# A change to a kernel

A Trainium2 kernel in raw Bass. Each change is traced through the code before it is run; then its result is given, and at the end why.

## The inputs

From the reference program:

~~~python
D_MODEL = 1024
BATCH = 1
SEQ = 512
DEPTH = 1
D_FF = 2816
A_WIDTH = 512
A_GROUPS = 8
A_GROUP_DIM = A_WIDTH // A_GROUPS
CHUNK = 128
B_HEADS = 8
B_QK_DIM = 64
B_V_DIM = 2 * B_QK_DIM
B_WIDTH = B_HEADS * B_V_DIM
ROPE_THETA = 500000.0
ROT_DIM = B_QK_DIM // 4
Q_BLOCK = 128
NORM_EPS = 1e-6
LN_EPS = 1e-5
COL_SIZES = (D_MODEL, D_MODEL, 2 * A_WIDTH,
             B_HEADS * 2 * B_QK_DIM, B_HEADS * 2 * B_QK_DIM, B_WIDTH)
IN_COLS = sum(COL_SIZES)
COL_SPLITS = tuple(int(c) for c in np.cumsum(COL_SIZES)[:-1])
_first_inputs = first_inputs
_narrow_inputs = first_inputs
D_SSM = 512
SSM_GROUP = 16
N_SSM_GROUPS = D_SSM // SSM_GROUP
SSM_STATE = 64
D_ATTN = D_MODEL - D_SSM
HEAD_DIM = 64
N_Q_HEADS = D_ATTN // HEAD_DIM
N_KV_HEADS = 2
Q_PER_KV = N_Q_HEADS // N_KV_HEADS
KV_DIM = N_KV_HEADS * HEAD_DIM
D_IN = D_SSM + D_ATTN + 2 * KV_DIM
WINDOW = 128
BLOCK = 128
N_BUCKETS = 32
MAX_DISTANCE = 128
CONV_WIDTH = 3
N_MOD = 6
EPS = 1e-6
NEG_INF = -1e30
def setup_inputs(seed=0):
    out = dict(first_inputs(seed))
    for name, value in second_inputs(seed + 1).items():
        if name != "x":
            out[name + "_2"] = value
    return out
def setup_inputs(seed=0):
    import zlib
    import numpy as np
    out = dict(_drawn_inputs(seed))
    spreads = {}
    factors = {'a_ln_gain': 4.415,
     'a_ln_bias': 4.485,
     'b_lambda_q1': 53.12,
     'norm1_w_2': 4.799,
     'lam_re_2': 64.0,
     'lam_im_2': 38.496,
     'log_dt_2': 45.56,
     'ssm_b_re_2': 48.976,
     'ssm_b_im_2': 52.64,
     'ssm_c_re_2': 53.52,
     'ssm_c_im_2': 51.296,
     'b_glu_2': 8.0,
     'q_norm_w_2': 8.0,
     'k_norm_w_2': 8.0,
     'sinks_2': 189.535,
     'out_norm_ssm_2': 6.604,
     'out_norm_attn_2': 6.439,
     'norm2_w_2': 4.353,
     'conv_b_2': 8.0}
    for name, (base, spread) in spreads.items():
        noise = np.random.default_rng([zlib.crc32(name.encode()), seed]).standard_normal(out[name].shape)
        drawn = base * np.exp(spread * noise) if base else spread * noise
        out[name] = jnp.asarray(drawn.astype(out[name].dtype))
    for name, factor in factors.items():
        out[name] = (out[name] * factor).astype(out[name].dtype)
    return out
~~~

## The kernel

This version passes the check below. Parts that the changes do not touch are left out, as marked.

~~~python
import itertools
import math
from contextlib import ExitStack
import numpy as np
import concourse.bass as bass
from concourse import mybir
F32 = mybir.dt.float32
F32R = mybir.dt.float32r
BF16 = mybir.dt.bfloat16
I32 = mybir.dt.int32
ALU = mybir.AluOpType
ACT = mybir.ActivationFunctionType
AX = mybir.AxisListType
P = 128
T = 512
TB = T // P
D = 1024
KD = D // P
FF = 2816
KF = FF // P
# ... lines 21 to 23 left out
QK = 64
# ... lines 25 to 28 left out
NS = 16
SG = 16
WIN = 128
NQ = 8
NKV = 2
# ... lines 34 to 36 left out
PC = 256
# ... lines 38 to 42 left out
MOD_SLOTS = 4
MOD_STEPS = KD + 2
CHUNK = 8
NC = T // CHUNK
NPOW = CHUNK + 1
QUAD = NS // 4
# ... lines 49 to 53 left out
MOD_AT = {"ffn1": 0, "ffn2": BESIDE_STEPS}
# ... lines 55 to 73 left out
ROWS = {}
# ... lines 75 to 93 left out
def build(nc, inp, rel_onehot, out):
    def col_major(w):
        return w.rearrange("l (k p) n -> p (l k) n", p=P)
    rot_dram = nc.dram_tensor("rotations", (P, 2, NS * NC), F32).ap()
    wb_dram = nc.dram_tensor("chunk_inputs", (P, NS, 2, 2, P // 2), F32).ap()
# ... lines 99 to 102 left out
    with ExitStack() as ctx:
# ... lines 104 to 106 left out
        def S(name):
            if name not in sems:
                sems[name] = ctx.enter_context(nc.semaphore(name))
            return sems[name]
        B = [ctx.enter_context(nc.psum_tensor(f"bank{i}", [P, T], F32)) for i in range(8)]
# ... lines 112 to 115 left out
        tmp = sb("tmp", [P, 6, T])
        rstd = sb("rstd", [P, T])
        ident = sb("ident", [P, P])
# ... lines 119 to 123 left out
        stat = sb("stat", [P, 96])
# ... lines 125 to 136 left out
        def col(name, i):
            t, a, _ = ROWS[name]
# ... lines 139 to 142 left out
        def col_at(name, i, off=0):
            t, a, _ = ROWS[name]
# ... lines 145 to 154 left out
        h_hi, h_lo, tz, ca_out = overlay(
# ... lines 156 to 176 left out
        vg, u_g, ya_hi, ya_lo, qT, kT, vtok, ga, gb, aT, m_hi, m_lo, yb_hi, yb_lo, ln_g, ln_b, wsT, ws_in, bs, qk_raw0, qk_raw1 = overlay(
# ... lines 178 to 182 left out
            (4, "gb", [P, KD, T], F32), (0, "aT", [P, 2, T], F32),
            (12, "m_hi", [P, KD, T], F32R), (36, "m_lo", [P, KD, T], F32R), (20, "yb_hi", [P, KD, T], F32R), (28, "yb_lo", [P, KD, T], F32R),
            (12, "ln_g", [P, A_W], F32), (13, "ln_b", [P, A_W], F32),
            (28, "wsT", [P, A_G, P], F32), (30, "ws_in", [P, A_G, P], F32), (32, "bs", [P, 4, P], F32),
# ... lines 187 to 198 stand in the diff
            (32, "pT", [P, 2, 2, T], F32), (36, "prob", [P, 2, 4, 2 * P], F32),
            (12, "z_hi", [P, 4, T], F32R), (24, "z_lo", [P, 4, T], F32R), (4, "yat_sq", [P, 4, T], F32),
        )
        pw = powers[:, 0:2 * NS * NPOW].rearrange("p (w s d) -> p w s d", w=2, s=NS)
        mags = powers[:, 2 * NS * NPOW:3 * NS * NPOW].rearrange("p (s d) -> p s d", s=NS)
        rot_t = powers[:, 3 * NS * NPOW:3 * NS * NPOW + NPOW + NC]
        pw_back = powers_back[:, 0:2 * NS * CHUNK].rearrange("p (w s d) -> p w s d", w=2, s=NS)
        skip = powers_back[:, 2 * NS * CHUNK:].rearrange("p (s h) -> p s h", s=NS)
# ... lines 207 to 218 stand in the diff
            return B[5 if name == "ps" else 7]
        def sw_cols(first, u):
            return stat[:, first + 4 * (u % 2):first + 4 * (u % 2) + 4]
        sb("shared_area", [P, 2 * KF * T])
        def used(n, quarters=4):
            return 4 * n + quarters
        def panel(buf, n, k, c):
            return buf[n % 2][:, :k * c].rearrange("p (k c) -> p k c", k=k)
        X_OF = {"start": ("x_turned", 1), "ffn1": ("ffn1_x", 5), "mixer": ("mixer_x", 1), "ffn2": ("ffn2_x", 5),
                "mix2": ("mix2_x", 1), "ffn3": ("ffn3_x", 5)}
        NORM_PARTS = {"n1": (KD, KD), "nm": (KD, 2), "n2": (KD, 2), "p1": (KD, 2), "ps": (4, 4), "pa": (4, 4), "p2": (KD, 2)}
        NORMS = list(NORM_PARTS)
        NORM, NORM_SQ, NORM_SUM = {}, {}, {}
# ... lines 232 to 241 left out
        def wait_x(eng, stage, k):
            name, first = X_OF[stage]
            eng.wait_ge(S(name), first + k)
# ... lines 245 to 251 left out
            return B[t % 4]
        MIX = BASE["mixer"]
        MIX2 = BASE["mix2"]
# ... lines 255 to 261 stand in the diff
        BEFORE = {name: (part[0], part[3]) for name, part in BEFORE.items()}
        W_IN_COL = {"v_gm": 2 * D + A_W, "qk0": 2 * D + 2 * A_W, "qk1": 2 * D + 2 * A_W + T, "qk2": 3 * D + 2 * A_W,
                    "qk3": 3 * D + 2 * A_W + T, "v0": 4 * D + 2 * A_W, "v1": 4 * D + 2 * A_W + T}
# ... lines 265 to 280 left out
        def o_of(h):
            return qT[:, h, :].rearrange("p (b n) -> p b n", b=TB)
# ... lines 283 to 288 stand in the diff
            param, _, tap = name.partition(":")
            source = inp[param][0, int(tap)] if tap else (inp[param][0] if inp[param].shape[0] == 1 else inp[param])
            if len(source.shape) == 1:
# ... lines 292 to 297 left out
            eng.dma_start(rows[at:at + n, tile, :], source).then_inc(S("rows_landed"), 16)
        block = ctx.enter_context(nc.Block())
        @block.sync
        def _(sp):
            def load(n, source, k, c):
                if isinstance(n, int):
                    if n >= 2:
                        sp.wait_ge(S("w_split"), n - 1)
# ... lines 306 to 326 left out
            def load_ffn(name, gate, up, gate_col, up_col, down):
                base = BASE[name]
                gate_v, up_v, down_v = col_major(gate), col_major(up), col_major(down)
                first = 0
                if base == 0:
                    load(0, gate_v[:, :, gate_col:gate_col + PC], KD, PC)
                    load(1, up_v[:, :, up_col:up_col + PC], KD, PC)
                    first = 1
# ... lines 335 to 344 left out
            def load_tokens(name, w, at):
                base = PART[name][0]
                for half in range(2):
                    load(base + half, w[:, 4 * half:4 * half + 4, at:at + T], 4, T)
            def load_features(name, w, at, first=0, end=None):
                base, panels, _ = PART[name]
                for i in range(first, end or panels):
                    load(base + i, w[:, :, at + i * PC:at + (i + 1) * PC], KD, PC)
            x_v = inp["x"].rearrange("o (b p) d -> p (o b) d", p=P)
            for q in range(D // PC):
                sp.dma_start(x_in[:, :, q * PC:(q + 1) * PC], x_v[:, :, q * PC:(q + 1) * PC]).then_inc(S(f"x_landed{q}"), 16)
            load_ffn("ffn1", inp["ffn1_w_gate"], inp["ffn1_w_up"], 0, 0, inp["ffn1_w_down"])
            w_in = col_major(inp["w_in"])
# ... lines 358 to 362 left out
            for i in range(2):
                load(PART["a_proj"][0] + i, col_major(inp["a_w_proj"])[:, :, i * T:(i + 1) * T], 4, T)
            load_features("g_b", w_in, D)
            load_features("b_proj", col_major(inp["b_w_proj"]), 0)
# ... lines 367 to 386 stand in the diff
                for half in range(2):
                    sp.wait_ge(S(f"out_turned{half}"), b + 1)
                sp.dma_start(out_v[:, b, :], x_in[:, b, :]).then_inc(S("out_stored"), 16)
            sp.wait_ge(S("out_stored"), 16 * TB)
        @block.gpsimd
        def _(pool):
# ... lines 393 to 405 left out
            def beside(name, behind=None):
                first = MOD_AT[name]
                groups = sum(end - start for start, end, mods, _ in PHASES[name] if mods)
                with pool.Fori(0, groups) as i:
                    for k in range(KD):
                        pool.wait_ge(S("mod_step"), i * MOD_STEPS + (first * MOD_STEPS + k + 1))
                        pool.dma_start(mod_raw[:, k % MOD_SLOTS, :], wm[:, k, bass.ds(i * T + first * T, T)])\
                            .then_inc(S(f"mod_landed{k % MOD_SLOTS}"), 16)
                    if behind:
                        behind(i)
            def split(n):
                pool.wait_ge(S("w_hi_done"), n + 1)
                s = n % 2
                pool.tensor_tensor(w_lo[s][:], w_raw[s][:], w_hi[s][:].bitcast(F32), ALU.subtract).then_inc(S("w_split"), 1)
# ... lines 420 to 429 left out
            def norm(name, before):
                tiles, direct = NORM_PARTS[name]
                for k in range(tiles - direct):
                    wait_x(pool, before, k)
                    done(pool.tensor_tensor(tmp[:, min(k, 1), :], x[:, k, :], x[:, k, :], ALU.mult))
                    if k:
                        ins = pool.tensor_tensor(tmp[:, 0, :], tmp[:, 0, :], tmp[:, 1, :], ALU.add)
# ... lines 437 to 470 left out
            for t in range(2):
                for a in range(CHUNK):
                    late, b = divmod(a, TB)
# ... lines 474 to 481 left out
        def _(act):
# ... lines 483 to 495 left out
            def norm_squares(name, tiles, ready, between={}):
                count, direct = NORM_PARTS[name]
                for d in range(direct):
                    if d in between:
                        split(between[d])
                    ready(act, count - direct + d)
                    if d >= 2:
                        act.wait_ge(S("norm_summed"), NORM_SUM[name] + d - 1)
                    act.activation(tmp[:, 2 + d % 2, :], tiles[:, count - direct + d, :], ACT.Square).then_inc(S("norm_sq"), 1)
            def norm_root(name, width=D):
                act.wait_ge(S("norm_summed"), sums_of(name))
                act.activation(rstd[:], sum_bank(name)[:], ACT.Abs_reciprocal_sqrt, scale=1.0 / width, bias=eps_col).then_inc(S("norm_root"), 1)
# ... lines 508 to 515 left out
            def norm(name, tiles, ready, shift=None, panel=None, between={}):
                norm_squares(name, tiles, ready, between)
                norm_root(name)
                split(panel)
                norm_cast(name, shift=shift)
# ... lines 521 to 599 left out
            def tokens(name, evacuate):
                n = PART[name][0]
                split(n + 2)
                for b in range(TB):
                    if b == TB - 1:
                        split(n + 3)
                    act.wait_ge(S("pe_done"), used(n + 1, b + 1))
                    evacuate(b)
# ... lines 608 to 655 left out
            def beside(u):
                for name, t in beside_done(u):
# ... lines 658 to 661 left out
                    if name != "a_proj":
                        act.wait_ge(S("pe_done"), used(n + i, 2 * per + 2))
                        dst, out = {"g_a": (ga, "g_a_out"), "g_b": (gb, "g_b_out")}[name]
# ... lines 665 to 682 left out
            def o_out(u):
# ... lines 684 to 702 left out
            for h in range(HEADS):
                act.wait_ge(S("yb_h"), h + 1)
                act.copy(yb_hi[:, h, :], tmp[:, h % 4, :]).then_inc(S("yb_hi_out"), 1)
# ... lines 706 to 714 left out
            def m_hi_out(t):
                act.wait_ge(S("m_h"), t + 1)
                act.copy(m_hi[:, t, :], tmp[:, t % 4, :]).then_inc(S("m_hi_out"), 1)
            parts("b_proj", m_hi_out)
            parts("w_out")
            norm("n2", x, lambda eng, k: wait_x(eng, "mixer", k), panel=BASE["ffn2"] + 1)
            swiglu("ffn2")
# ... lines 722 to 763 stand in the diff
                act.wait_ge(S("sw_max"), u + 1)
                for h in range(4):
                    p = prob[:, u % 2, h, lo:]
                    act.activation(p, p, ACT.Exp, bias=sw_cols(48, u)[:, h:h + 1], accum_out=sw_cols(56, u)[:, h:h + 1]).then_inc(S("sw_exp"), 1)
                act.activation(sw_cols(64, u), sw_cols(64, u), ACT.Exp).then_inc(S("sw_exp"), 1)
            def sw_turned(u):
                if u >= 2:
                    act.wait_ge(S("sw_pv"), u - 1)
                for i, kb in enumerate(SW_BLOCKS[u]):
                    act.wait_ge(S("sw_t"), SW_BEFORE[u] + i + 1)
                    act.copy(pT[:, u % 2, kb, :], B[2 * (u % 2) + kb][:]).then_inc(S("sw_t_out"), 1)
            def sw_out(u):
                b, n = SW_UNITS[u]
                act.wait_ge(S("sw_pv"), u + 1)
                o = B[7][:].rearrange("p (j two q) -> p j two q", j=2, two=2)
                for half in range(2):
                    rows_of = slice(64 * half, 64 * half + 64)
                    act.copy(yat[rows_of, 2 * n:2 * n + 2, b * P:(b + 1) * P], o[rows_of, :, half, :]).then_inc(S("sw_out"), 1)
            def s5_gelu(tiles):
                for t in tiles:
                    act.wait_ge(S("y_t"), t + 1)
                    act.activation(ys[:, t, :].rearrange("p (c t) -> p t c", t=CHUNK), turned_bank(t)[:].rearrange("p (t c) -> p t c", t=CHUNK),
                                   ACT.Gelu_apprx_tanh).then_inc(S("z_out"), 1)
                for t in tiles:
                    act.wait_ge(S("z_out"), t + 1)
                    act.copy(z_hi[:, t, :], ys[:, t, :]).then_inc(S("z_hi_out"), 1)
            def gates(tiles):
# ... lines 791 to 817 stand in the diff
                act.activation(yat_sq[:, k, :], yat[:, k, :], ACT.Square).then_inc(S("yat_squared"), 1)
            norm_cast("ps", h_hi[:, 0:4])
            norm_root("pa", T)
            norm_cast("pa", h_hi[:, 4:8])
# ... lines 822 to 824 left out
            norm("p2", x, lambda eng, k: wait_x(eng, "mix2", k), panel=BASE["ffn3"] + 1, shift=lambda k: mod[:, 24 + k:25 + k])
            base = BASE["ffn3"]
            with act.Fori(0, GU_STEPS) as i:
                for half in range(2):
                    split(i * 2 + (base + 2 + half), base + half)
                    for t in range(2):
                        act.wait_ge(S("pe_done"), i * 8 + (4 * base + 4 * half + 2 * t + 2))
                        act.wait_ge(S("hid"), i * 2 + (HID["ffn3"] + t + 1))
                        act.activation(tmp[:, 2 * half + t, :], B[2 * half + t][:], ACT.Identity,
                                       scale=col_at("conv_w_2:2", i * 2, KF * half + t),
                                       bias=col_at("conv_b_2", i * 2, KF * half + t)).then_inc(S("ffn3_own"), 1)
# ... lines 836 to 846 left out
        def _(dve):
            done = Steps(dve, S("dve_done"))
            def split(n, i=None):
# ... lines 850 to 857 left out
                dve.tensor_tensor(w_lo[s][:], w_raw[s][:], w_hi[s][:].bitcast(F32), ALU.subtract).then_inc(S("w_split"), 1)
            def norm(name, tiles, gain, shift=None, hi=None, lo=None, width=D, panel=None):
                hi, lo = (h_hi, h_lo) if hi is None else (hi, lo)
                count, at = NORM_PARTS[name][0], NORM[name]
# ... lines 862 to 867 left out
                for k in range(count + 1):
# ... lines 869 to 875 left out
                    if k:
                        dve.wait_ge(S("norm_hi"), at + k)
                        h, hi_k = tmp[:, 2 + (k - 1) % 4, :], hi[:, k - 1, :].bitcast(F32)
                        if shift is None:
                            ins = dve.tensor_tensor(lo[:, k - 1, :], h, hi_k, ALU.subtract)
                        else:
                            ins = dve.scalar_tensor_tensor(lo[:, k - 1, :], h, shift(k - 1), hi_k, ALU.add, ALU.subtract)
# ... lines 883 to 1271 left out
            n, panels, _ = PART["b_proj"]
# ... lines 1273 to 1285 left out
            n, panels, _ = PART["w_out"]
            for i in range(panels):
                for t in range(2 * i, 2 * i + 2):
                    dve.wait_ge(S("pe_done"), used(n + i, 2 * (t % 2) + 2))
# ... lines 1290 to 1294 left out
            down("ffn2", lambda k: 0.5)
            dve.wait_ge(S("mod_made"), 2)
            for i, name in enumerate(("norm1_w_2", "norm2_w_2")):
# ... lines 1298 to 1318 stand in the diff
                dve.wait_ge(S("scan_in"), 4 * half + 2)
                done(dve.tensor_tensor(t[0], t[0], t[1], ALU.add))
                dve.wait_ge(S("scan_in"), 4 * half + 4)
# ... lines 1322 to 1327 left out
                for part, (first, second, op) in enumerate(((cosine, sine, ALU.subtract), (sine, cosine, ALU.add))):
                    done(dve.tensor_tensor(t[0], t[1], first, ALU.mult))
                    done(dve.tensor_tensor(t[2], t[3], second, ALU.mult))
# ... lines 1331 to 1356 stand in the diff
                p = prob[:, u % 2]
                if u == 0:
                    dve.wait_ge(S("bias_landed"), 16)
                if u >= 2:
                    dve.wait_ge(S("sw_t"), SW_BEFORE[u - 1])
                for odd in range(2):
                    first = 4 * n + odd
                    dve.wait_ge(S("sw_s"), 2 * u + odd + 1)
                    dve.tensor_tensor(p[:, odd:odd + 3:2, lo:], B[2 * (u % 2) + odd][:].rearrange("p (h k) -> p h k", h=2)[:, :, lo:],
                                      bias[:, first:first + 3:2, lo:], ALU.add).then_inc(S("sw_read"), 1)
# ... lines 1367 to 1371 left out
                dve.tensor_scalar(sw_cols(48, u), sw_cols(72, u), -1.0, None, ALU.mult).then_inc(S("sw_max"), 1)
            def sw_scale(u):
                lo = P if SW_UNITS[u][0] == 0 else 0
                p = prob[:, u % 2, :, lo:]
                dve.wait_ge(S("sw_exp"), 5 * (u + 1))
# ... lines 1377 to 1406 stand in the diff
            n, panels, _ = PART["w_out2"]
            for i in range(panels):
                for t in range(2 * i, 2 * i + 2):
                    dve.wait_ge(S("pe_done"), used(n + i, 2 * (t % 2) + 2))
# ... lines 1411 to 1438 left out
        def _(pe):
# ... lines 1440 to 1453 left out
            def chunk_steps(h, b):
                return h[:, b::TB]
            def token_terms(n, k, c, b, hi, lo, k0=0, own=block_of):
                wh, wl = panel(w_hi, n, k, c), panel(w_lo, n, k, c)
                for i in range(k):
                    yield own(hi[:, k0 + i], b), wh[:, i, :]
                    yield own(hi[:, k0 + i], b), wl[:, i, :]
                    yield own(lo[:, k0 + i], b), wh[:, i, :]
            def stream(out_ap, terms, total, first=True, last=True):
                for i, (stationary, moving) in enumerate(terms):
                    mm = pe.matmul(out_ap, stationary, moving, start=first and i == 0, stop=last and i == total - 1)
                return mm
            def norm(name, only=None):
# ... lines 1467 to 1686 left out
            def beside(count):
                for _ in itertools.islice(tiles, count):
                    pass
# ... lines 1690 to 1740 left out
            for i in range(2):
                pe.wait_ge(S("w_split"), n + i + 1)
# ... lines 1743 to 1745 left out
            norm("n2")
            gate_up("ffn2", "n2", silu_free("ffn2"))
# ... lines 1748 to 1816 stand in the diff
                    for odd in range(2):
                        half = slice(64 * odd, 64 * odd + 64)
                        mm = pe.matmul(B[2 * (u % 2) + odd][:, slot * 2 * P + lo:(slot + 1) * 2 * P], q2T[half, 2 * n + slot, b * P:(b + 1) * P],
                                       k2T[half, n, (b - 1) * P + lo:(b + 1) * P], start=True, stop=True)
                        if slot:
                            mm.then_inc(S("sw_s"), 1)
            def sw_turn(u):
                pe.wait_ge(S("sw_p"), u + 1)
                for kb in SW_BLOCKS[u]:
                    for h in range(4):
                        mm = pe.transpose(B[2 * (u % 2) + kb][:, h * P:(h + 1) * P], prob[:, u % 2, h, kb * P:(kb + 1) * P], ident[:])
                    mm.then_inc(S("sw_t"), 1)
            def sw_values(u):
                b, n = SW_UNITS[u]
# ... lines 1831 to 1843 stand in the diff
                    for late in range(2):
                        for t in range(2):
                            own = slice(64 * t, 64 * t + 64)
                            pe.matmul(chunk_bank(q)[own, j * P:(j + 1) * P], uc[own, QUAD * q + j, late, :], tz[own, QUAD * q + j, late, :],
                                      start=j == 0 and late == 0, stop=False)
            def from_states(q):
                pe.wait_ge(S("ca_landed"), 16)
                pe.wait_ge(S("scan_out"), 2 * (q // 2) + 2)
                for j in range(4):
                    for part in range(2):
                        for t in range(2):
                            own = slice(64 * t, 64 * t + 64)
                            mm = pe.matmul(chunk_bank(q)[own, j * P:(j + 1) * P], state[own, part, QUAD * q + j, :], ca_out[own, QUAD * q + j, part, :],
# ... lines 1857 to 1863 stand in the diff
                    for t in range(2):
                        own = slice(64 * t, 64 * t + 64)
                        mm = pe.matmul(turned_bank(q)[own, a * NC:(a + 1) * NC],
# ... lines 1867 to 1869 left out
            def glu(t):
                n = PART["glu"][0]
                if t == 0:
                    pe.wait_ge(S("w_split"), n + 1)
                    pe.wait_ge(S("z_split"), 4)
                    pe.wait_ge(S("z_out"), 4)
# ... lines 1876 to 1910 stand in the diff
            for part, ks in enumerate(((0, 1, 2, 3), (4, 5, 6, 7))):
                for i in range(2):
                    pe.wait_ge(S("w_split"), n + i + 1)
                    by_k(n + i, [out2_bank(2 * i), out2_bank(2 * i + 1)], h_hi, h_lo,
                         lambda k: pe.wait_ge(S("norm_split"), NORM["pa"] + k - 3 if k >= 4 else NORM["ps"] + k + 1), ks)
# ... lines 1916 to 1961 left out
~~~

## The check

Each version is built for the chip and then run in the instruction-level simulator with its race detector on. The run must end, and the outputs must be finite and agree with the reference within bounds. A version can fail by a data race, a semaphore race, a deadlock, NaN or inf, wrong values, a read of memory that it has not written, or a refusal by the build. The simulator fills memory that was never written with NaN and refuses most reads of bytes that still belong to an earlier tile.

## Change 1, to the kernel above

~~~diff
--- before.py
+++ after.py
@@ -187,12 +187,12 @@
             (36, "qk_raw0", [P, TB, T], F32), (40, "qk_raw1", [P, TB, T], F32),
         )
         qk_raw = [qk_raw0, qk_raw1]
-        (u2t, scan_t, ys, q2T, k2T, v2, wb, state, gate, uc, oc, rotc, yat, bias, q_sq, k_sq, pT, prob,
+        (u2t, scan_t, ys, q2T, k2T, v2, wb, gate, uc, oc, rotc, yat, bias, q_sq, k_sq, pT, prob,
          z_hi, z_lo, yat_sq) = overlay(
             2 * KF,
             (0, "u2t", [P, NS, 2, TB, SG], F32), (0, "scan_t", [P, 4, NS // 2, NC], F32), (0, "ys", [P, 4, T], F32),
             (4, "q2T", [P, 4, T], F32), (8, "k2T", [P, NKV, T], F32), (10, "v2", [P, TB, NKV, 2, QK], F32),
-            (12, "wb", [P, NS, 2, 2, P // 2], F32), (16, "state", [P, 2, NS, NC], F32), (16, "gate", [P, 4, T], F32),
+            (12, "wb", [P, NS, 2, 2, P // 2], F32), (16, "gate", [P, 4, T], F32),
             (20, "uc", [P, NS, 2, NC], F32), (20, "oc", [P, 4, T], F32), (24, "rotc", [P, 2, NS, NC], F32),
             (28, "yat", [P, 4, T], F32), (40, "bias", [P, NQ, 2 * P], F32),
             (4, "q_sq", [P, TB, T], F32), (8, "k_sq", [P, TB, NKV * QK], F32),
@@ -207,12 +207,18 @@
         SW_UNITS = [(b, n) for b in range(TB) for n in range(NKV)]
         SW_BLOCKS = [(1,) if b == 0 else (0, 1) for b, _ in SW_UNITS]
         SW_BEFORE = [sum(len(k) for k in SW_BLOCKS[:u]) for u in range(len(SW_UNITS) + 1)]
+        def u2_bank(b):
+            return B[(4, 5, 6, 4)[b]]
+        def u_bank(q):
+            return B[(5, 6, 4, 5)[q]]
+        def input_bank(half, part):
+            return B[((6, 4), (5, 6))[half][part]]
         def chunk_bank(q):
-            return B[4 + q % 2]
+            return B[(4, 7, 4, 7)[q]]
         def turned_bank(q):
-            return B[(6, 4, 5, 6)[q]]
+            return B[(5, 6, 4, 5)[q]]
         def glu_bank(t):
-            return B[(4, 5, 6, 4)[t]]
+            return B[(6, 4, 5, 6)[t]]
         def out2_bank(t):
             return B[(4, 6, 5, 0, 1, 2, 3, 4)[t]]
         def sum_bank(name):
@@ -255,7 +261,7 @@
         MIX_PARTS = (("v_gm", 0, 2, 4), ("u_gm", 2, 2, 4), ("qk0", 4, 2, 4), ("qk1", 6, 2, 4), ("qk2", 8, 2, 4),
                      ("v0", 10, 2, 4), ("qk3", 12, 2, 4), ("v1", 14, 2, 4), ("g_a", 16, 4, 8), ("a_proj", 20, 2, 8),
                      ("g_b", 22, 4, 8), ("b_proj", 26, 4, 8), ("w_out", 30, 4, 8))
-        MIX2_PARTS = (("u2", 0, 2, 4), ("q2", 2, 2, 4), ("kv2", 4, 1, 4), ("glu", 5, 1, 4), ("w_out2", 6, 4, 8))
+        MIX2_PARTS = (("q2", 0, 2, 4), ("kv2", 2, 1, 4), ("u2", 3, 2, 4), ("glu", 5, 1, 4), ("w_out2", 6, 4, 8))
         PART = {name: (MIX + first, panels, outs) for name, first, panels, outs in MIX_PARTS}
         PART.update({name: (MIX2 + first, panels, outs) for name, first, panels, outs in MIX2_PARTS})
         BEFORE = {b[0]: a for parts in (MIX_PARTS, MIX2_PARTS) for a, b in zip(parts, parts[1:])}
@@ -283,6 +289,7 @@
         eps_col, half_pi_col, ln_eps_col = (small[:, i:i + 1] for i in (20, 21, 22))
         eps_width_col = {T: EPS * T, D: EPS * D}
         q2_raw = tmp[:, 0:4, :]
+        state = tmp[:, 0:4, :].rearrange("p a b -> p (a b)").rearrange("p (w s c) -> p w s c", w=2, s=NS)
         k2_raw = tmp[:, 4, :].rearrange("p (b n) -> p b n", b=TB)
         def load_row(eng, name):
             tile, at, n = ROWS[name]
@@ -367,20 +374,18 @@
             load_features("w_out", col_major(inp["w_out"]), 0)
             load_ffn("ffn2", inp["ffn2_w_gate"], inp["ffn2_w_up"], 0, 0, inp["ffn2_w_down"])
             w_in = col_major(inp["w_in_2"])
-            load_tokens("u2", w_in, 0)
+            load_tokens("q2", w_in, T)
             wait_x(sp, "ffn2", KD - 1)
             sp.dma_start(wb[:], wb_dram[:]).then_inc(S("tables_landed"), 16)
             sp.dma_start(rotc[:].rearrange("p w s c -> p w (s c)"), rot_dram[:]).then_inc(S("tables_landed"), 16)
-            load_tokens("q2", w_in, T)
             load(PART["kv2"][0], w_in[:, :, 2 * T:2 * T + PC], KD, PC)
+            load_tokens("u2", w_in, 0)
             load(PART["glu"][0], col_major(inp["w_glu_2"]), 4, T)
-            load_features("w_out2", col_major(inp["w_out_2"]), 0, 0, 2)
-            sp.wait_ge(S("pe_done"), used(PART["kv2"][0]))
+            sp.wait_ge(S("pe_done"), used(PART["u2"][0] + 1))
             sp.wait_ge(S("kernels_stored"), 32 * CHUNK)
             sp.dma_start(tz[:], kernels_dram[:]).then_inc(S("tz_landed"), 16)
             sp.dma_start(ca_out[:], ca_dram[:]).then_inc(S("ca_landed"), 16)
-            load_features("w_out2", col_major(inp["w_out_2"]), 0, 2, 3)
-            load_features("w_out2", col_major(inp["w_out_2"]), 0, 3, 4)
+            load_features("w_out2", col_major(inp["w_out_2"]), 0)
             load_ffn("ffn3", inp["w_up_2"], inp["w_up_2"], 0, FF, inp["w_down_2"])
             out_v = out.rearrange("o (b p) d -> p (o b) d", p=P)
             for b in range(TB):
@@ -722,42 +727,44 @@
             down("ffn2")
             act.wait_ge(S("mod_made"), 2)
             norm("p1", x, lambda eng, k: wait_x(eng, "ffn2", k), panel=BASE["mix2"] + 1, shift=lambda k: mod[:, k:k + 1])
-            n = PART["u2"][0]
-            split(n + 2)
-            for b in range(TB):
-                act.wait_ge(S("pe_done"), used(n + 1, b + 1))
-                for t in range(2):
-                    act.copy(u2t[:, :, t, b, :].rearrange("p (k j) h -> p k j h", k=4),
-                             B[b][:].rearrange("p (k t j h) -> p t k j h", k=4, t=2, j=4)[:, t]).then_inc(S("u2_out"), 1)
-            split(n + 3)
-            for q in (0, 2):
-                act.wait_ge(S("u_t"), q + 1)
-                act.copy(uc[:, QUAD * q:QUAD * q + QUAD].rearrange("p s t c -> p (s t c)"), B[4 + q][:]).then_inc(S("u_even"), 1)
             n = PART["q2"][0]
             split(n + 2)
             for b in range(TB):
                 act.wait_ge(S("pe_done"), used(n + 1, b + 1))
                 act.copy(q2_raw[:, b, :], B[b][:]).then_inc(S("q2_out"), 1)
-            act.wait_ge(S("q2_out"), TB)
-            act.activation(q_sq[:], q2_raw[:], ACT.Square).then_inc(S("qk2_sq"), 1)
-            split(n + 3)
+                act.activation(q_sq[:, b, :], B[b][:], ACT.Square).then_inc(S("q2_out"), 1)
             act.wait_ge(S("qk2_ssq"), 1)
             act.activation(stat[:, 0:32], stat[:, 0:32], ACT.Sqrt, scale=1.0 / QK, bias=eps_col).then_inc(S("qk2_root"), 1)
-            n = PART["kv2"][0]
+            split(n + 3)
             for b in range(TB):
-                act.wait_ge(S("pe_done"), used(n, b + 1))
+                act.wait_ge(S("pe_done"), used(n + 2, b + 1))
                 act.copy(k2_raw[:, b, :], B[b][:, 0:NKV * QK]).then_inc(S("kv2_out"), 1)
                 for twice in range(2):
                     act.copy(v2[:, b, :, twice, :], B[b][:, NKV * QK:2 * NKV * QK].rearrange("p (n d) -> p n d", n=NKV)).then_inc(S("kv2_out"), 1)
             act.wait_ge(S("kv2_out"), 3 * TB)
-            act.activation(k_sq[:], k2_raw[:], ACT.Square).then_inc(S("qk2_sq"), 1)
-            split(n + 2)
+            act.activation(k_sq[:], k2_raw[:], ACT.Square).then_inc(S("k2_sq"), 1)
+            split(n + 4)
             act.wait_ge(S("qk2_ssq"), 2)
             act.activation(stat[:, 32:40], stat[:, 32:40], ACT.Sqrt, scale=1.0 / QK, bias=eps_col).then_inc(S("qk2_root"), 1)
             for f in range(6):
                 act.wait_ge(S("qk2_t"), f + 1)
-                dst = q2T[:, f, :] if f < 4 else k2T[:, f - 4, :]
-                act.copy(dst, B[4 + f % 2][:]).then_inc(S("qk2_t_out"), 1)
+                if f < 4:
+                    act.copy(q2T[:, f, :], B[f][:]).then_inc(S("qk2_t_out"), 1)
+                else:
+                    act.copy(k2T[:, f - 4, :], B[f - 2][:]).then_inc(S("qk2_t_out"), 1)
+            def u2_moved(b):
+                first = PART["u2"][0]
+                act.wait_ge(S("pe_done"), used(first, b + 1) if b < 3 else used(first + 1))
+                for t in range(2):
+                    act.copy(u2t[:, :, t, b, :].rearrange("p (k j) h -> p k j h", k=4),
+                             u2_bank(b)[:].rearrange("p (k t j h) -> p t k j h", k=4, t=2, j=4)[:, t]).then_inc(S("u2_out"), 1)
+            def u_moved(q):
+                act.wait_ge(S("u_t"), q + 1)
+                act.copy(uc[:, QUAD * q:QUAD * q + QUAD].rearrange("p s t c -> p (s t c)"), u_bank(q)[:]).then_inc(S("u_moved"), 1)
+            def chunk_out(q):
+                act.wait_ge(S("o_made"), q + 1)
+                act.copy(oc[:, q, :].rearrange("p (a j h) -> p j a h", a=CHUNK, j=4),
+                         chunk_bank(q)[:].rearrange("p (j a h) -> p j a h", j=4, a=CHUNK)).then_inc(S("o_out"), 1)
             def sw_exp(u):
                 b, n = SW_UNITS[u]
                 lo = P if b == 0 else 0
@@ -791,27 +798,50 @@
                 for t in tiles:
                     act.wait_ge(S("pe_done"), used(PART["glu"][0], t + 1))
                     act.activation(gate[:, t, :], glu_bank(t)[:], ACT.Sigmoid, bias=col("b_glu_2", t)).then_inc(S("glu_gate"), 1)
+            u2_moved(0)
+            u2_moved(1)
             sw_exp(0)
+            u2_moved(2)
             sw_exp(1)
-            for u in range(0, 6, 2):
-                sw_turned(u)
-                sw_turned(u + 1)
-                sw_out(u)
-                sw_out(u + 1)
-                sw_exp(u + 2)
-                sw_exp(u + 3)
-                if u == 2:
-                    act.wait_ge(S("scan_out"), 4)
-                    s5_gelu((0, 1, 2))
-                    s5_gelu((3,))
-                if u == 4:
-                    gates(range(4))
+            sw_turned(0)
+            sw_turned(1)
+            sw_out(0)
+            u2_moved(3)
+            sw_out(1)
+            u_moved(0)
+            sw_exp(2)
+            for q in (1, 2, 3):
+                u_moved(q)
+            sw_exp(3)
+            split(PART["glu"][0])
+            sw_turned(2)
+            sw_turned(3)
+            sw_out(2)
+            sw_out(3)
+            chunk_out(0)
+            chunk_out(1)
+            act.wait_ge(S("scan_out"), 4)
+            s5_gelu((0, 1))
+            chunk_out(2)
+            chunk_out(3)
+            s5_gelu((2, 3))
+            sw_exp(4)
+            sw_exp(5)
+            sw_turned(4)
+            sw_turned(5)
+            gates((0, 1))
+            sw_out(4)
+            gates((2, 3))
+            split(PART["glu"][0] + 1)
+            sw_out(5)
+            sw_exp(6)
+            norm_squares("ps", ys, lambda eng, k: eng.wait_ge(S("glu_out"), k + 1))
+            sw_exp(7)
+            split(PART["glu"][0] + 2)
+            norm_root("ps", T)
             sw_turned(6)
             sw_turned(7)
-            split(PART["glu"][0] + 2)
-            norm_squares("ps", ys, lambda eng, k: eng.wait_ge(S("glu_out"), k + 1))
             sw_out(6)
-            norm_root("ps", T)
             sw_out(7)
             act.wait_ge(S("sw_out"), 2 * len(SW_UNITS))
             for k in range(4):
@@ -1298,21 +1328,14 @@
                 at = 8 + 24 * i
                 done(dve.scalar_tensor_tensor(gain2[:, i, :], mod[:, at:at + 8], 1.0, cols(name), ALU.add, ALU.mult))
             norm("p1", x, lambda k: gain2[:, 0, k:k + 1], lambda k: mod[:, k:k + 1], panel=BASE["mix2"] + 1)
-            n = PART["u2"][0]
-            split(n + 2)
-            split(n + 3)
-            for q in (1, 3):
-                dve.wait_ge(S("u_t"), q + 1)
-                dve.tensor_copy(uc[:, QUAD * q:QUAD * q + QUAD].rearrange("p s t c -> p (s t c)"), B[4 + q][:]).then_inc(S("u_odd"), 1)
             def chunks(half):
-                re, im = (B[4 + 2 * half + part][:].rearrange("p (s c) -> p s c", c=NC) for part in range(2))
+                re, im = (input_bank(half, part)[:].rearrange("p (s c) -> p s c", c=NC) for part in range(2))
                 own = slice(NS // 2 * half, NS // 2 * half + NS // 2)
                 cosine, sine = rotc[:, 0, own], rotc[:, 1, own]
                 t = [scan_t[:, i] for i in range(4)]
                 dve.wait_ge(S("bu"), half + 1)
                 if half == 0:
                     dve.wait_ge(S("tables_landed"), 32)
-                    dve.wait_ge(S("bu"), 2)
                     done(dve.memset(state[:, :, :, 0:1], 0.0))
                 for i, (a, w) in enumerate(((re, cosine), (im, sine), (im, cosine), (re, sine))):
                     dve.tensor_tensor(t[i], a, w, ALU.mult).then_inc(S("scan_in"), 1)
@@ -1331,26 +1354,28 @@
                     ins = dve.tensor_tensor(state[:, part, own, 1:NC], t[0][:, :, 0:NC - 1], t[2][:, :, 0:NC - 1], op)
                     ins.then_inc(S("scan_out"), 1)
                     dve.wait_ge(S("scan_out"), 2 * half + part + 1)
-            chunks(0)
             n = PART["q2"][0]
             split(n + 2)
-            chunks(1)
             q_v = q2_raw[:].rearrange("p b (h d) -> p (b h) d", d=QK)
             k_v = k2_raw[:].rearrange("p b (h d) -> p (b h) d", d=QK)
-            dve.wait_ge(S("qk2_sq"), 1)
-            dve.tensor_reduce(stat[:, 0:32], q_sq[:].rearrange("p b (h d) -> p (b h) d", d=QK), AX.X, ALU.add).then_inc(S("qk2_ssq"), 1)
-            split(n + 3)
+            for b in range(TB):
+                dve.wait_ge(S("q2_out"), 2 * b + 2)
+                ins = dve.tensor_reduce(stat[:, 8 * b:8 * b + 8], q_sq[:, b, :].rearrange("p (h d) -> p h d", d=QK), AX.X, ALU.add)
+                if b < TB - 1:
+                    done(ins)
+            ins.then_inc(S("qk2_ssq"), 1)
             dve.wait_ge(S("qk2_root"), 1)
             done(dve.reciprocal(stat[:, 0:32], stat[:, 0:32]))
             done(dve.tensor_tensor(q_v, q_v, spread(stat[:, 0:32], [P, 32, QK]), ALU.mult))
+            split(n + 3)
             dve.tensor_tensor(q_v, q_v, gains[:, 2:3, :].to_broadcast([P, 32, QK]), ALU.mult).then_inc(S("qk2_made"), 1)
-            dve.wait_ge(S("qk2_sq"), 2)
+            dve.wait_ge(S("k2_sq"), 1)
             dve.tensor_reduce(stat[:, 32:40], k_sq[:].rearrange("p b (h d) -> p (b h) d", d=QK), AX.X, ALU.add).then_inc(S("qk2_ssq"), 1)
+            split(n + 4)
             dve.wait_ge(S("qk2_root"), 2)
             done(dve.reciprocal(stat[:, 32:40], stat[:, 32:40]))
             done(dve.tensor_tensor(k_v, k_v, spread(stat[:, 32:40], [P, 8, QK]), ALU.mult))
             dve.tensor_tensor(k_v, k_v, gains[:, 3:4, :].to_broadcast([P, 8, QK]), ALU.mult).then_inc(S("qk2_made"), 1)
-            split(PART["kv2"][0] + 2)
             def sw_max(u):
                 b, n = SW_UNITS[u]
                 lo = P if b == 0 else 0
@@ -1377,30 +1402,31 @@
                 done(dve.tensor_tensor(sw_cols(80, u), sw_cols(56, u), sw_cols(64, u), ALU.add))
                 done(dve.reciprocal(sw_cols(80, u), sw_cols(80, u)))
                 dve.tensor_tensor(p, p, sw_cols(80, u).unsqueeze(2).to_broadcast([P, 4, 2 * P - lo]), ALU.mult).then_inc(S("sw_p"), 1)
-            def chunk_out(q):
-                dve.wait_ge(S("o_made"), q + 1)
-                dve.tensor_copy(oc[:, q, :].rearrange("p (a j h) -> p j a h", a=CHUNK, j=4),
-                                chunk_bank(q)[:].rearrange("p (j a h) -> p j a h", j=4, a=CHUNK)).then_inc(S("o_out"), 1)
             def z_split(tiles):
                 for t in tiles:
                     dve.wait_ge(S("z_hi_out"), t + 1)
                     dve.tensor_tensor(z_lo[:, t, :], ys[:, t, :], z_hi[:, t, :].bitcast(F32), ALU.subtract).then_inc(S("z_split"), 1)
-            sw_max(0)
-            sw_max(1)
-            for u in range(0, 8, 2):
+            for u in (0, 2):
+                sw_max(u)
+                sw_max(u + 1)
                 sw_scale(u)
                 sw_scale(u + 1)
-                if u == 4:
-                    z_split(range(4))
-                if u < 6:
-                    sw_max(u + 2)
-                    sw_max(u + 3)
-                if u == 0:
-                    for q in range(4):
-                        chunk_out(q)
+            chunks(0)
+            chunks(1)
+            sw_max(4)
+            sw_max(5)
+            split(PART["glu"][0])
+            z_split(range(4))
+            sw_scale(4)
+            sw_scale(5)
+            sw_max(6)
+            sw_max(7)
             for t in range(4):
                 dve.wait_ge(S("glu_gate"), t + 1)
                 dve.tensor_tensor(ys[:, t, :], ys[:, t, :], gate[:, t, :], ALU.mult).then_inc(S("glu_out"), 1)
+            split(PART["glu"][0] + 1)
+            sw_scale(6)
+            sw_scale(7)
             split(PART["glu"][0] + 2)
             norm("ps", ys, lambda k: col("out_norm_ssm_2", k), hi=h_hi[:, 0:4], lo=h_lo[:, 0:4], width=T)
             norm("pa", yat, lambda k: col("out_norm_attn_2", k), hi=h_hi[:, 4:8], lo=h_lo[:, 4:8], width=T)
@@ -1748,69 +1774,72 @@
             down("ffn2")
             pe.wait_ge(S("mod_made"), 2)
             norm("p1")
-            tokens("u2", None, "p1", chunk_steps)
+            tokens("q2", None, "p1")
+            n = PART["kv2"][0]
+            pe.wait_ge(S("w_split"), n + 1)
+            for b in range(TB):
+                pe.wait_ge(S("q2_out"), 2 * b + 2)
+                stream(B[b][:, 0:PC], token_terms(n, KD, PC, b, h_hi, h_lo), 3 * KD).then_inc(S("pe_done"), 1)
+            def u2_products():
+                first = PART["u2"][0]
+                for b, half in ((0, 0), (1, 0), (2, 0), (0, 1), (1, 1), (2, 1), (3, 0), (3, 1)):
+                    if b == 0:
+                        pe.wait_ge(S("w_split"), first + half + 1)
+                    if (b, half) == (3, 0):
+                        pe.wait_ge(S("u2_out"), 2)
+                    for j, (stationary, moving) in enumerate(token_terms(first + half, 4, T, b, h_hi, h_lo, 4 * half, chunk_steps)):
+                        mm = pe.matmul(u2_bank(b)[:], stationary, moving, start=half == 0 and j == 0, stop=half == 1 and j == 11)
+                        if j == 11 and (half or b == 3):
+                            mm.then_inc(S("pe_done"), 4 if (b, half) == (3, 1) else 1)
+                        yield
+            u2 = u2_products()
+            def project(count):
+                for _ in itertools.islice(u2, count):
+                    pass
+            def turned_queries():
+                pe.wait_ge(S("kv2_out"), 3 * TB)
+                pe.wait_ge(S("qk2_made"), 1)
+                for f in range(4):
+                    for b in range(TB):
+                        mm = pe.transpose(B[f][:, b * P:(b + 1) * P], q2_raw[:, b, f * P:(f + 1) * P], ident[:])
+                    mm.then_inc(S("qk2_t"), 1)
+            def turned_keys():
+                pe.wait_ge(S("qk2_made"), 2)
+                for n in range(NKV):
+                    pe.wait_ge(S("qk2_t_out"), n + 3)
+                    for b in range(TB):
+                        head = k2_raw[:, b, n * QK:(n + 1) * QK]
+                        for twice in range(2):
+                            mm = pe.matmul(B[2 + n][twice * QK:(twice + 1) * QK, b * P:(b + 1) * P], head, ident[:], start=True, stop=True)
+                    mm.then_inc(S("qk2_t"), 1)
             def chunk_turn(q):
                 pe.wait_ge(S("u2_out"), 2 * TB)
+                if q == 3:
+                    pe.wait_ge(S("u_moved"), 1)
                 for j in range(4):
                     for half in range(2):
-                        mm = pe.matmul(B[4 + q][:, (2 * j + half) * NC:(2 * j + half + 1) * NC],
+                        mm = pe.matmul(u_bank(q)[:, (2 * j + half) * NC:(2 * j + half + 1) * NC],
                                        u2t[:, QUAD * q + j].rearrange("p t b h -> p (t b h)"), ident[:, half::2], start=True, stop=True)
                 mm.then_inc(S("u_t"), 1)
             def chunk_inputs(half):
                 pe.wait_ge(S("tables_landed"), 32)
-                pe.wait_ge(S("u_even"), half + 1)
-                pe.wait_ge(S("u_odd"), half + 1)
+                pe.wait_ge(S("u_moved"), 3 + half)
+                if half:
+                    pe.wait_ge(S("scan_in"), 4)
                 for s in range(NS // 2):
                     st = NS // 2 * half + s
                     for part in range(2):
                         for late in range(2):
                             for t in range(2):
                                 own = slice(64 * t, 64 * t + 64)
-                                mm = pe.matmul(B[4 + 2 * half + part][own, s * NC:(s + 1) * NC], wb[own, st, part, late, :],
+                                mm = pe.matmul(input_bank(half, part)[own, s * NC:(s + 1) * NC], wb[own, st, part, late, :],
                                                uc[own, st, late, :], start=late == 0, stop=late == 1)
                 mm.then_inc(S("bu"), 1)
-            n = PART["q2"][0]
-            for half in range(2):
-                pe.wait_ge(S("w_split"), n + half + 1)
-                for b in range(TB):
-                    if half == 0:
-                        pe.wait_ge(S("u2_out"), 2 * b + 2)
-                    mm = stream(B[b][:], token_terms(n + half, 4, T, b, h_hi, h_lo, 4 * half), 12, half == 0, half == 1)
-                    if half:
-                        mm.then_inc(S("pe_done"), 1)
-                    elif b == TB - 1:
-                        mm.then_inc(S("pe_done"), 4)
-                    if half == 0 and b == 0:
-                        for q in range(4):
-                            chunk_turn(q)
-                    if half == 0 and b >= 2:
-                        chunk_inputs(b - 2)
-            n = PART["kv2"][0]
-            pe.wait_ge(S("w_split"), n + 1)
-            for b in range(TB):
-                pe.wait_ge(S("q2_out"), b + 1)
-                stream(B[b][:, 0:PC], token_terms(n, KD, PC, b, h_hi, h_lo), 3 * KD).then_inc(S("pe_done"), 1)
-            pe.wait_ge(S("scan_in"), 4)
-            for f in range(6):
-                if f == 0:
-                    pe.wait_ge(S("qk2_made"), 1)
-                if f == 4:
-                    pe.wait_ge(S("qk2_made"), 2)
-                if f >= 2:
-                    pe.wait_ge(S("qk2_t_out"), f - 1)
-                for b in range(TB):
-                    if f < 4:
-                        mm = pe.transpose(B[4 + f % 2][:, b * P:(b + 1) * P], q2_raw[:, b, f * P:(f + 1) * P], ident[:])
-                    else:
-                        head = k2_raw[:, b, (f - 4) * QK:(f - 3) * QK]
-                        for twice in range(2):
-                            mm = pe.matmul(B[4 + f % 2][twice * QK:(twice + 1) * QK, b * P:(b + 1) * P], head, ident[:], start=True, stop=True)
-                mm.then_inc(S("qk2_t"), 1)
-            pe.wait_ge(S("kv2_out"), 3 * TB)
-            pe.wait_ge(S("qk2_t_out"), 6)
             def sw_scores(u):
                 b, n = SW_UNITS[u]
                 lo = P if b == 0 else 0
+                if u == 0:
+                    pe.wait_ge(S("qk2_t_out"), 6)
                 if u >= 2:
                     pe.wait_ge(S("sw_t_out"), SW_BEFORE[u - 1])
                 for slot in range(2):
@@ -1831,13 +1860,16 @@
                 pe.wait_ge(S("sw_t_out"), SW_BEFORE[u + 1])
                 if u:
                     pe.wait_ge(S("sw_out"), 2 * u)
-                else:
-                    pe.wait_ge(S("scan_in"), 8)
+                if u == 4:
+                    pe.wait_ge(S("o_out"), 4)
                 products(B[7][:], [(v2[:, b - 1 + kb, n].rearrange("p w d -> p (w d)"), pT[:, u % 2, kb, :]) for kb in SW_BLOCKS[u]])\
                     .then_inc(S("sw_pv"), 1)
             def within_chunks(q):
-                if q < 2:
+                if q == 0:
                     pe.wait_ge(S("tz_landed"), 16)
+                    pe.wait_ge(S("scan_in"), 4)
+                elif q == 1:
+                    pe.wait_ge(S("sw_out"), 2 * 4)
                 else:
                     pe.wait_ge(S("o_out"), q - 1)
                 for j in range(4):
@@ -1857,7 +1889,9 @@
                                            start=False, stop=j == 3 and part == 1)
                 mm.then_inc(S("o_made"), 1)
             def turn_back(q):
-                pe.wait_ge(S("o_out"), max(q + 1, (0, 3, 4, 0)[q]))
+                pe.wait_ge(S("o_out"), q + 1)
+                if q < 2:
+                    pe.wait_ge(S("scan_in"), 8)
                 if q == 3:
                     pe.wait_ge(S("z_out"), 1)
                 for a in range(CHUNK):
@@ -1876,35 +1910,59 @@
                 if t == 3:
                     pe.wait_ge(S("glu_gate"), 1)
                 stream(glu_bank(t)[:], feature_terms(n, 4, T, t * P, z_hi, z_lo), 12).then_inc(S("pe_done"), 1)
-            def beside(u):
-                if u == 0:
-                    within_chunks(0)
-                    within_chunks(1)
-                    from_states(0)
-                    from_states(1)
-                    for q in (2, 3):
-                        within_chunks(q)
-                        from_states(q)
-                if u == 2:
-                    for q in range(4):
-                        turn_back(q)
-                if u == 4:
-                    for t in range(4):
-                        glu(t)
+            project(24)
+            turned_queries()
+            project(12)
+            turned_keys()
+            project(12)
             sw_scores(0)
             sw_scores(1)
-            for u in range(0, 6, 2):
-                sw_turn(u)
-                sw_turn(u + 1)
-                sw_scores(u + 2)
-                sw_values(u)
-                sw_scores(u + 3)
-                sw_values(u + 1)
-                beside(u)
+            project(30)
+            sw_turn(0)
+            project(6)
+            sw_turn(1)
+            sw_scores(2)
+            sw_values(0)
+            project(6)
+            sw_scores(3)
+            project(6)
+            sw_values(1)
+            for q in range(4):
+                chunk_turn(q)
+            chunk_inputs(0)
+            sw_turn(2)
+            sw_turn(3)
+            sw_scores(4)
+            sw_values(2)
+            chunk_inputs(1)
+            sw_scores(5)
+            sw_values(3)
+            within_chunks(0)
+            within_chunks(1)
+            from_states(0)
+            from_states(1)
+            within_chunks(2)
+            within_chunks(3)
+            turn_back(0)
+            turn_back(1)
+            from_states(2)
+            from_states(3)
+            turn_back(2)
+            turn_back(3)
+            glu(0)
+            sw_turn(4)
+            glu(1)
+            sw_turn(5)
+            sw_scores(6)
+            glu(2)
+            sw_scores(7)
+            sw_values(4)
+            glu(3)
+            sw_values(5)
+            norm("ps")
             sw_turn(6)
             sw_turn(7)
             sw_values(6)
-            norm("ps")
             sw_values(7)
             norm("pa")
             n = PART["w_out2"][0]
~~~

### Trace

1. The diff, in order.
   - `overlay`: `state` leaves area slot 16; `gate` stays there.
   - New `u2_bank` (4,5,6,4), `u_bank` (5,6,4,5), `input_bank` ((6,4),(5,6)); changed `chunk_bank` (4,7,4,7), `turned_bank` (5,6,4,5), `glu_bank` (6,4,5,6).
   - `MIX2_PARTS`: q2 panels 0–1, kv2 2, u2 3–4, glu 5, w_out2 6–9.
   - `state` becomes a view of `tmp[:, 0:4, :]`, the bytes of `q2_raw`.
   - SP: loads reordered; `tz`/`ca_out` wait for the end of u2.
   - ACT: q2 copy and square from PSUM (`q2_out` twice per b), `k2_sq`, `u2_moved`, `u_moved`, `chunk_out`, new unit order.
   - DVE: per-block q sums, new order, `chunk_out` gone, `bu` 2 wait gone.
   - PE: u2 as a generator, straight-line schedule, new waits.

2. Size of `state`: 2·16·64 = 2048 floats, and `tmp[:, 0:4]` is 4·512 = 2048. Could the memset hit queries still being transposed? DVE reaches `chunks(0)` after `sw_max(0)`, which waits `sw_s`; `sw_scores(0)` waits `qk2_t_out` 6, so every transpose of `q2_raw` has been copied out. The next writer of `tmp` is ACT's `norm_squares("ps", ...)`, behind `glu_out`, hence behind glu, turn_back and `from_states`. Pool's share of "ps" is zero tiles (`(4, 4)`). Closed both ways.

3. Panels. ACT splits 1 (norm), 2, 3, 4, then `split(PART["glu"][0])` = 5, 6, 7; DVE splits the same sequence. Loads run 0,1,2,3,4,5, then 6 to 9, matching the part numbers. The body of `split` is left out. Panel 5 takes panel 3's buffer, and `split(5)` on ACT follows `u2_moved(3)`, which waited for the whole of u2. Panel 6 replaces 4, also finished; panel 7 replaces 5 after `gates((2, 3))` saw all four glu outputs.

4. `pe_done` for u2, relative to 4·first: (0,0), (1,0), (2,0) add nothing; (0,1), (1,1), (2,1) give 1, 2, 3; (3,0) gives 4; (3,1) adds 4, giving 8. `used(first, b + 1)` asks 1, 2, 3 and `used(first+1)` asks 8. The value 4 is reached only when panel 3's last product is done. The generator yields 8·12 = 96; the calls take 24+12+12+30+6+6+6 = 96. No product is lost.

5. Banks 4 and 5 are opened in `project(24)` and left open across transposes. By the Trainium skill's PSUM page a starting matmul clears only its own bank and quadrants, and the interleaved writes go to banks 0–3 and 7. Tile 3 reuses bank 4: `pe.wait_ge(S("u2_out"), 2)` waits for both copies of `u2_moved(0)`.

6. q2 and kv2. PE waits `q2_out` 2b+2 before block b of kv2: copy and square both done. DVE reduces `q_sq[:, b]` into `stat[:, 8b:8b+8]`, the (b h) order of `q_v`; blocks 0–2 are waited by `done`, block 3 carries `qk2_ssq`. Does `q_sq` at slot 4 collide with `q2T`? `q2T` is written after `qk2_t`, which follows `qk2_made` 1. `k_sq` and `k2T` at 8 are ordered by `qk2_made` 2. `turned_queries` overwrites B[0..3] after `kv2_out` 12. `turned_keys` reuses B[2], B[3] after `qk2_t_out` 3 and 4, exactly f=2 and f=3 copied.

7. Chunk path banks. `chunk_turn`: banks 5, 6, 4 after `u2_out` 8; q=3 in bank 5 after `u_moved` 1. `chunk_inputs(0)` takes 6 and 4 after `u_moved` 3. `chunk_inputs(1)` takes 5 (`u_moved` 4) and 6 (`scan_in` 4: both `re` and both `im` reads done). `within_chunks(0)` takes 4 after `scan_in` 4. `within_chunks(1)` takes 7 after `sw_out` 8, two per unit for units 0–3. q=2, 3 wait `o_out` 1, 2.

8. `turn_back(0)`, `(1)` take 5, 6 after `scan_in` 8; `(2)` takes 4 after `o_out` 3; `(3)` takes 5 after `z_out` 1. Glu 6, 4, 5 follow `z_out` 4; glu(3) in bank 6 follows `glu_gate` 1. Bank 7 returns to attention through `if u == 4: pe.wait_ge(S("o_out"), 4)`. The removed `scan_in` 8 on `sw_values(0)` guarded a bank the scan no longer uses.

9. Could "ps" sums in bank 5 meet the read of glu(2)? The first square follows `gates((2, 3))` on ACT, a strict FIFO per the Trainium skill's PSUM page, with `sw_out(5)` and `sw_exp(6)` between. PE's `norm` body is left out, but it sums those squares, the first of which completes behind the gate reads.

10. Area slots. `u2t`, `scan_t`, `ys` share 0–3: `bu` follows all chunk turns on PE, and `ys` follows `scan_out` 4. `oc[:, q]` is exactly the 512 floats of `uc` quad q, written after `o_made` q+1, and both `chunk_inputs` come earlier. Thus dropping DVE's `bu` 2 exposes nothing: `state` no longer touches the area. `z_hi` over `wb` follows `scan_out` 4. `tz` over `h_hi` and `ca_out` over `h_lo` wait for u2, the last reader.

11. Deadlock, early. ACT `u2_moved(1)` needs (1,1), in `project(30)` after `sw_scores(1)`; its (3,0) part needs only `u2_moved(0)`. `sw_turn(0)` needs `sw_exp(0)`, next on ACT. `sw_values(0)` precedes `sw_out(0)`; `u2_moved(3)` needs (3,1), which PE reaches after `sw_scores(3)`, asking `sw_t_out` 2, already given. `sw_values(1)` asks `sw_out` 2.

12. Deadlock, middle. `chunk_inputs(1)` needs DVE `chunks(0)`, after `sw_scale(3)`, needing `sw_exp` 20; ACT gives this before `sw_turned(2)`. `sw_scores(4)` asks `sw_t_out` 4, units 0–2. `sw_values(3)` asks `sw_out` 6. `s5_gelu((0, 1))` needs turn_back 0 and 1, which PE issues before `from_states(2)`. No cycle.

13. Deadlock, late. DVE `sw_max(4)`, `(5)`, split 5 and `z_split` release glu(0). `sw_turn(4)` and `(5)` follow `sw_exp(4)`, `(5)`; `gates((0, 1))` frees glu(3); `sw_out(4)` needs `sw_values(4)`, before glu(3); `sw_values(5)` asks `sw_out` 10. `sw_max(7)` needs `sw_scores(7)`, asking unit 5 turned, done before the gates. `norm("ps")` precedes `sw_turn(6)`, while the squares need `glu_out` only. `sw_scale(7)` needs `sw_exp` 40, behind squares that PE serves.

14. Unit double buffers: `sw_max(u)` comes after `sw_scale(u-2)` on DVE, including 4 after 3 and 6 after 5, and waits `SW_BEFORE[u - 1]` for `prob`; `sw_turned(u)` waits `sw_pv` u-1 for `pT`. ACT reads PSUM in `chunk_out` with three free dimensions, as in the u2 copy; legal by the Trainium skill's PSUM page.

15. Weighing: no fault was found. The riskiest new access is `state` over `q2_raw`, closed by `pe.wait_ge(S("qk2_t_out"), 6)` in `sw_scores(0)`; second is bank 7 shared by chunks and attention, closed by `sw_out` 8 and `o_out` 4. The residual risk lies in left-out helpers. The forecast is a pass.

Verdict before the run: it passes the check (chance of passing: 85 in 100).

### Result

The version passed the check. It also gave the right result on a Trainium2 chip.

## Why change 1 passed

A near version read memory that it had not written, or went out of bounds:

~~~text
RuntimeError: Attempt to read data for sbuf tensor wb (id: 139) accessed memory that's potentially conflicting with
  - state (line 105, 
~~~

From that version to this one:

~~~diff
--- before.py
+++ after.py
@@ -188,10 +188,10 @@
         )
         qk_raw = [qk_raw0, qk_raw1]
-        (u2t, scan_t, ys, q2T, k2T, v2, wb, state, gate, uc, oc, rotc, yat, bias, q_sq, k_sq, pT, prob,
+        (u2t, scan_t, ys, q2T, k2T, v2, wb, gate, uc, oc, rotc, yat, bias, q_sq, k_sq, pT, prob,
          z_hi, z_lo, yat_sq) = overlay(
             2 * KF,
             (0, "u2t", [P, NS, 2, TB, SG], F32), (0, "scan_t", [P, 4, NS // 2, NC], F32), (0, "ys", [P, 4, T], F32),
             (4, "q2T", [P, 4, T], F32), (8, "k2T", [P, NKV, T], F32), (10, "v2", [P, TB, NKV, 2, QK], F32),
-            (12, "wb", [P, NS, 2, 2, P // 2], F32), (16, "state", [P, 2, NS, NC], F32), (16, "gate", [P, 4, T], F32),
+            (12, "wb", [P, NS, 2, 2, P // 2], F32), (16, "gate", [P, 4, T], F32),
             (20, "uc", [P, NS, 2, NC], F32), (20, "oc", [P, 4, T], F32), (24, "rotc", [P, 2, NS, NC], F32),
             (28, "yat", [P, 4, T], F32), (40, "bias", [P, NQ, 2 * P], F32),
@@ -290,4 +290,5 @@
         eps_width_col = {T: EPS * T, D: EPS * D}
         q2_raw = tmp[:, 0:4, :]
+        state = tmp[:, 0:4, :].rearrange("p a b -> p (a b)").rearrange("p (w s c) -> p w s c", w=2, s=NS)
         k2_raw = tmp[:, 4, :].rearrange("p (b n) -> p b n", b=TB)
         def load_row(eng, name):
~~~

The easiest place to break is the scan's `state`. `wb` holds 16·2·2·64 = 4096 floats per partition, eight 512-float slots from 12, so 12 to 19. `state` holds 2·16·64 = 2048 floats and stood at 16 to 19, over `wb` for `st` 8 to 15, the half that `chunk_inputs(1)` reads.

The kernel before protected this with `dve.wait_ge(S("bu"), 2)` before the memset of `state`. Change 1 drops that wait. It also makes `chunk_inputs(1)` wait for `scan_in` 4, which DVE raises only after that memset. With `state` in slot 16, bytes in the second half of `wb` would therefore be overwritten before their read on every schedule.

The line that keeps this right is `state = tmp[:, 0:4, :]...`. Its bytes are the queries' `q2_raw`, and `pe.wait_ge(S("qk2_t_out"), 6)` in `sw_scores(0)`, which `sw_max(0)` waits behind, puts their last read before the memset.

The near version differs only in the placement of `state`. Its message names a read of `wb` conflicting with `state`; the instruction is likely a `chunk_inputs(1)` matmul. The rule, that no write through one overlay name may fall between another name's write of the same bytes and the read of what it wrote, comes from the code and the message.

The trace in hindsight. The forecast was right. Step 10 decided it: it ties the dropped `bu` 2 to `state` leaving the area, though it never says that `wb` reaches slots 16 to 19. Step 2 closes the new home of `state`. One detail of step 13 is false: the squares do not need `glu_out` only, since in `norm_squares` the third and fourth also wait for `norm_summed`; the pass shows that this makes no deadlock. Step 11 is loose: six of the products of (3,1) come before `sw_scores(3)`, and only its last six, with the `pe_done`, come after. Recounted: 96 products, `pe_done` 1, 2, 3, 4, 8, `sw_exp` 20 and 40, `sw_t_out` 2 and 4.

Step 3 leans on the left-out body of `split`, and step 9 on PE's left-out `norm` and on ACT's queue order. The first square's own `glu_out` 1 does not cover glu(2). The simulator pass settles these for the checker; the chip run shows a right result there. Step 14's "three free dimensions" rests on no sentence of the PSUM page, which gives only dtype and access.

To carry over. When a reorder drops a wait that guarded an overlay, compute the slot range of every name there from its shape, and check whether a later read of one now waits on an instruction that follows the overwrite. When a buffer moves to other bytes, find the wait that follows their last read.
